# A change to a kernel

A Trainium2 kernel in Tile for eight cores. Each change is traced through the code before it is run; then its result is given, and at the end why.

## The inputs

From the reference program:

~~~python
D_MODEL = 1024
BATCH = 1
SEQ = 512
DEPTH = 2
GRID_W = 64
CTX_LEN = 256
N_MIXERS = 3
Q_BLOCK = 128
ROPE_BASE = 10000.0
NORM_EPS = 1e-6
DIFF_DH = 64
DIFF_HEADS = D_MODEL // (2 * DIFF_DH)
GQA_DH = 128
GQA_HEADS = D_MODEL // GQA_DH
GQA_KV_HEADS = max(GQA_HEADS // 4, 1)
GQA_GROUP = GQA_HEADS // GQA_KV_HEADS
GLA_HEADS = 4
GLA_DK = D_MODEL // 2
GLA_DV = D_MODEL
GLA_DK_H = GLA_DK // GLA_HEADS
GLA_DV_H = GLA_DV // GLA_HEADS
GLA_GATE_RANK = 16
GLA_TAU = 16.0
GLA_CHUNK = 64
FFN_HIDDEN = ((8 * D_MODEL // 3 + 255) // 256) * 256
N_A = len(range(0, DEPTH, N_MIXERS))
N_B = len(range(1, DEPTH, N_MIXERS))
N_C = len(range(2, DEPTH, N_MIXERS))
kernel_name = 'hybrid_diff_gqa_gla_prefix_dit'
~~~

The reference program's inputs, by name, type and shape, before any split over the cores:

~~~text
x: bfloat16 [1, 512, 1024]
c: bfloat16 [1, 1024]
ctx: bfloat16 [1, 256, 1024]
c_ctx: bfloat16 [1024]
ada_w: bfloat16 [2, 1024, 6144]
ada_b: bfloat16 [2, 6144]
norm1_g: bfloat16 [2, 1024]
norm2_g: bfloat16 [2, 1024]
ffn_w_gu: bfloat16 [2, 1024, 5632]
ffn_w_down: bfloat16 [2, 2816, 1024]
diff_w_in: bfloat16 [1, 1024, 3072]
diff_w_out: bfloat16 [1, 1024, 1024]
diff_q_norm: bfloat16 [1, 64]
diff_k_norm: bfloat16 [1, 64]
diff_lambda_q1: bfloat16 [1, 64]
diff_lambda_k1: bfloat16 [1, 64]
diff_lambda_q2: bfloat16 [1, 64]
diff_lambda_k2: bfloat16 [1, 64]
diff_subln: bfloat16 [1, 128]
gqa_w_in: bfloat16 [1, 1024, 1536]
gqa_w_out: bfloat16 [1, 1024, 1024]
gqa_q_norm: bfloat16 [1, 128]
gqa_k_norm: bfloat16 [1, 128]
gla_w_in: bfloat16 [0, 1024, 3072]
gla_gate_w1_fwd: bfloat16 [0, 1024, 16]
gla_gate_w2_fwd: bfloat16 [0, 16, 512]
gla_gate_b_fwd: bfloat16 [0, 512]
gla_gate_w1_bwd: bfloat16 [0, 1024, 16]
gla_gate_w2_bwd: bfloat16 [0, 16, 512]
gla_gate_b_bwd: bfloat16 [0, 512]
gla_out_norm: bfloat16 [0, 256]
gla_w_out: bfloat16 [0, 1024, 1024]
~~~

## The kernel

This version passes the check below.

~~~python
import math
import numpy as np
import concourse.bass as bass
from concourse import mybir
from concourse.kernels.custom_comms.mesh import tile_mesh_einops_device
BF = mybir.dt.bfloat16
FH = mybir.dt.float16
F32 = mybir.dt.float32
ACTF = mybir.ActivationFunctionType
OP = mybir.AluOpType
AX = mybir.AxisListType
GROUPS = [list(range(8))]
ALL = ("core_a", "core_b", "hbm")
EPS = 1e-6
LAMBDA_INIT = 0.2
NM = 32
N = 256
HID = 352
KT = [(0, 128), (128, 128), (256, 96)]
def input_shard_spec():
    return {
        "x": (None, ALL, None),
        "ctx": (None, ALL, None),
        "c": (None, ALL),
        "c_ctx": (ALL,),
        "ada_w": (None, ALL, None),
        "ffn_w_down": (None, ALL, None),
    }
def rope_tables(dh):
    q = dh // 4
    half = dh // 2
    inv = (10000.0 ** (-np.arange(0, half, 2, dtype=np.float32) / np.float32(half))).astype(np.float32)
    tok = np.arange(512)
    tok = tok.reshape(8, 2, 32).transpose(1, 0, 2).reshape(-1)
    cos = np.zeros((128, 512), np.float32)
    sin = np.zeros((128, 512), np.float32)
    for p in range(128):
        d = p % dh
        pos = (tok // 64 if d < half else tok % 64).astype(np.float32)
        ang = pos * inv[(d % half) % q]
        cos[p] = np.cos(ang)
        sign = -1.0 if (d % half) < q else 1.0
        sin[p] = sign * np.sin(ang)
    return cos, sin
def kernel(tc, ins, outs):
    nc = tc.nc
    out = outs[0][0] if len(outs[0].shape) == 3 else outs[0]
    cos0, sin0 = rope_tables(64)
    cos1, sin1 = rope_tables(128)
    tabs = {n: nc.inline_tensor(a, name=n) for n, a in dict(cos0=cos0, sin0=sin0, cos1=cos1, sin1=sin1).items()}
    eye = np.eye(128, dtype=np.float32)
    blk = np.zeros((128, 128), np.float32)
    blk[:64, :64] = 1
    blk[64:, 64:] = 1
    perm = np.zeros((128, 128), np.float32)
    for m in range(128):
        perm[m + 32 if (m % 64) < 32 else m - 32, m] = 1.0
    c16 = nc.inline_tensor(np.concatenate([eye, blk, perm, np.ones((128, 128), np.float32)], 1).astype(np.float16), name="c16")
    cf32 = nc.inline_tensor(np.concatenate([eye, perm], 1), name="cf32")
    def collective(dst, src, pattern, stream, a2a=False):
        kw = {"rearrange" if a2a else "repeat": pattern}
        tile_mesh_einops_device(tc, dst, src, replica_groups=GROUPS, stream=stream, **kw)
    pid = nc.sync.partition_id()
    with tc.sbuf_pool(name="w", bufs=1) as wp, tc.sbuf_pool(name="act", bufs=1) as ap, \
            tc.sbuf_pool(name="tmp", bufs=2) as tp, tc.psum_pool(name="ps", bufs=1) as pp, \
            tc.manual_schedule(engines={mybir.EngineType.PE, mybir.EngineType.Activation, mybir.EngineType.DVE,
                                        mybir.EngineType.Pool, mybir.EngineType.SP}):
        mark = {"pe": None}
        def mm(*a, **k):
            mark["pe"] = nc.tensor.matmul(*a, **k)
        def bank(shape, dt=F32):
            return pp.tile(shape, dt, name="b", tag="b", bufs=4)
        def load(dst, src, gate=True):
            d = nc.sync.dma_start(out=dst, in_=src)
            if gate and mark["pe"] is not None:
                tc.add_manual_dep(d.ins, mark["pe"].ins.name,
                                  mybir.DependencyInfo(mybir.DependencyClass.Sync, mybir.DependencyReason.DATA), reason="prefetch")
        cvec = ap.tile([128, 2], BF, name="cvec")
        with nc.allow_non_contiguous_dma(reason="two short vectors"):
            nc.scalar.dma_start(out=cvec[:, 0:1], in_=ins["c"][:, :].rearrange("o p -> p o"))
            nc.scalar.dma_start(out=cvec[:, 1:2], in_=ins["c_ctx"][:].rearrange("(p o) -> p o", o=1))
        adaA = wp.tile([128, 2048], BF, name="adaA")
        adaB = wp.tile([128, 4096], BF, name="adaB", tag="wd1")
        adaC = wp.tile([128, 6144], BF, name="adaC", tag="gu1")
        nc.sync.dma_start(out=adaA[:], in_=ins["ada_w"][0, :, 0:2048])
        xin = ap.tile([96, 1024], BF, name="xin", tag="mine")
        nc.sync.dma_start(out=xin[0:32, :], in_=ins["ctx"][0])
        nc.sync.dma_start(out=xin[32:96, :], in_=ins["x"][0])
        cst = wp.tile([128, 512], FH, name="cst")
        nc.scalar.dma_start(out=cst[:], in_=c16[:, :])
        ident, blk16, perm16, one16 = (cst[:, i * 128:(i + 1) * 128] for i in range(4))
        vec = wp.tile([128, 128], BF, name="vec")
        nc.vector.memset(vec[:], 0.0)
        vecb = wp.tile([128, 128], BF, name="vecb")
        nc.vector.memset(vecb[:], 0.0)
        nc.scalar.dma_start(out=vecb[0:96, :], in_=ins["ada_b"][:, :].rearrange("l (c f) -> (l c) f", f=128))
        nc.scalar.dma_start(out=vec[0:16, :], in_=ins["norm1_g"][:, :].rearrange("l (c f) -> (l c) f", f=128))
        nc.scalar.preload_act_table_set("natural_log_exp_and_others")
        def ada(l, c):
            if l:
                return adaC[:, c * 128:(c + 1) * 128]
            return adaA[:, c * 128:(c + 1) * 128] if c < 16 else adaB[:, c * 128 - 2048:c * 128 - 1920]
        w0 = wp.tile([128, 8, 3, 128], BF, name="w0")
        for j in range(3):
            load(w0[:, :, j, :], ins["diff_w_in"][0, :, bass.ds(pid * 128 + 1024 * j, 128)].rearrange("(k p) c -> p k c", p=128))
        nc.sync.dma_start(out=vec[16:32, :], in_=ins["norm2_g"][:, :].rearrange("l (c f) -> (l c) f", f=128))
        for j, n in enumerate(["diff_q_norm", "diff_k_norm"]):
            for s in range(2):
                nc.sync.dma_start(out=vec[32 + j:33 + j, 64 * s:64 * s + 64], in_=ins[n][:, :])
        for j, n in enumerate(["diff_subln", "gqa_q_norm", "gqa_k_norm"]):
            nc.sync.dma_start(out=vec[34 + j:35 + j, :], in_=ins[n][:, :])
        tab = {}
        for n in ("cos0", "sin0"):
            tab[n] = tp.tile([128, 512], F32, name=n, tag="qn" if n == "cos0" else "rot")
            load(tab[n][:], tabs[n][:, :])
        lamv = ap.tile([128, 4, 64], BF, name="lamv")
        for j, n in enumerate(["diff_lambda_q1", "diff_lambda_k1", "diff_lambda_q2", "diff_lambda_k2"]):
            load(lamv[:, j, :], ins[n][:, :].to_broadcast([128, 64]))
        cf = wp.tile([128, 256], F32, name="cf")
        load(cf[:], cf32[:, :])
        ce = ap.tile([128, 2], F32, name="ce")
        nc.scalar.activation(ce[:], cvec[:], ACTF.Exp, scale=-1.0)
        nc.vector.tensor_scalar_add(ce[:], ce[:], 1.0)
        nc.vector.reciprocal(ce[:], ce[:])
        cs = ap.tile([128, 2], F32, name="cs")
        nc.vector.tensor_tensor(out=cs[:], in0=ce[:], in1=cvec[:], op=OP.mult)
        ch = ap.tile([128, 4], FH, name="ch")
        nc.vector.tensor_copy(ch[:, 0:2], cs[:])
        nc.vector.tensor_tensor(out=ch[:, 2:4], in0=cs[:], in1=ch[:, 0:2], op=OP.subtract)
        modT = wp.tile([128, 2, 48, 2], F32, name="modT")
        vT = wp.tile([128, 128], F32, name="vT")
        bT = wp.tile([128, 96], F32, name="bT")
        def mod_send(name, pieces):
            n = sum(c1 - c0 for _, c0, c1 in pieces)
            ps = bank([128, 96, 4])
            mine = ap.tile([128, n, 2], F32, name=f"mm{name}")
            every = ap.tile([128, 8, n, 2], F32, name=f"me{name}", tag="ys", bufs=2)
            i = 0
            for l, c0, c1 in pieces:
                for c in range(c0, c1):
                    mm(ps[:, i, :], lhsT=ada(l, c), rhs=ch[:], start=True, stop=True)
                    i += 1
            lo = ap.tile([128, n, 2], F32, name=f"ml{name}")
            nc.vector.tensor_copy(lo[:], ps[:, 0:n, 2:4])
            nc.vector.tensor_tensor(out=mine[:], in0=ps[:, 0:n, 0:2], in1=lo[:], op=OP.add)
            collective(every[:].rearrange("p r a b -> p r (a b)"), mine[:].rearrange("p a b -> p (a b)"), "R p f -> S p R f", "mod")
            return every
        def mod_recv(name, pieces, every):
            i = 0
            for l, c0, c1 in pieces:
                m = c1 - c0
                red = ap.tile([128, m, 2], F32, name=f"mr{name}{l}")
                nc.vector.reduce_sum(red[:], every[:, :, i:i + m, :].rearrange("p r a b -> p a b r"), axis=AX.X)
                nc.vector.tensor_tensor(out=modT[:, l, c0:c1, :], in0=red[:],
                                        in1=bT[:, l * 48 + c0:l * 48 + c1].unsqueeze(2).to_broadcast([128, m, 2]), op=OP.add)
                i += m
        G1 = [wp.tile([128, 8, 2], F32, name=f"G1{l}") for l in range(2)]
        G2 = [wp.tile([128, 8, 2], F32, name=f"G2{l}") for l in range(2)]
        def gain(dst, l, seg, row):
            nc.vector.tensor_scalar_add(dst[:], modT[:, l, seg * 8:seg * 8 + 8, :], 1.0)
            nc.vector.tensor_tensor(out=dst[:], in0=dst[:],
                                    in1=vT[:, row:row + 8].unsqueeze(2).to_broadcast([128, 8, 2]), op=OP.mult)
        pa = [(0, 0, 16)]
        pb = [(0, 16, 48), (1, 0, 48)]
        ea = mod_send("a", pa)
        identb = wp.tile([128, 128], BF, name="identb")
        nc.vector.tensor_copy(identb[:], ident)
        oneb = wp.tile([128, 128], BF, name="oneb")
        nc.vector.memset(oneb[:], 1.0)
        epsc = wp.tile([128, 1], F32, name="epsc")
        nc.vector.memset(epsc[:], EPS)
        xT = [ap.tile([128, 8, NM], F32, name=f"xT{c}") for c in range(3)]
        psx = bank([128, 8, 96], BF)
        for t in range(8):
            nc.tensor.transpose(psx[:, t, :], xin[:, t * 128:(t + 1) * 128], identb[0:96, 0:96])
        for c in range(3):
            (nc.vector.tensor_copy if c else nc.scalar.copy)(xT[c][:], psx[:, :, c * NM:(c + 1) * NM])
        sqs, hs, halls = {}, {}, {}
        def square(c):
            sqs[c] = tp.tile([128, 8, NM], BF, name="sq", tag="sq", bufs=3)
            nc.scalar.activation(sqs[c][:], xT[c][:], ACTF.Square)
        def norm_stats(c):
            ps = bank([128, NM])
            for t in range(8):
                mm(ps[:], lhsT=oneb[:], rhs=sqs[c][:, t, :], start=t == 0, stop=t == 7)
            rs = tp.tile([128, NM], F32, name="rs", tag="rs", bufs=3)
            nc.scalar.activation(rs[:], ps[:], ACTF.Ln, scale=1.0 / 1024, bias=epsc[:])
            nc.scalar.activation(rs[:], rs[:], ACTF.Exp, scale=-0.5)
            return rs
        def norm_gain(c, G):
            k = 1 if c == 0 else 0
            xn = tp.tile([128, 8, NM], F32, name="xn", tag="xn", bufs=3)
            nc.vector.tensor_tensor(out=xn[:], in0=xT[c][:], in1=G[:, :, k:k + 1].to_broadcast([128, 8, NM]), op=OP.mult)
            return xn
        def norm_send(c, l, rs, xn, seg):
            k = 1 if c == 0 else 0
            nc.vector.tensor_tensor(out=xn[:], in0=xn[:], in1=rs[:].unsqueeze(1).to_broadcast([128, 8, NM]), op=OP.mult)
            h = ap.tile([128, 8, NM], FH, name=f"h{c}", tag=f"h{c}", bufs=2)
            nc.vector.tensor_tensor(out=h[:], in0=xn[:], in1=modT[:, l, seg * 8:seg * 8 + 8, k:k + 1].to_broadcast([128, 8, NM]), op=OP.add)
            hall = ap.tile([128, 8, 8, NM], FH, name=f"hall{c}", tag=f"hall{c}", bufs=2)
            collective(hall[:], h[:], "R p t f -> S p t R f", c)
            halls[c] = hall[:].rearrange("p t r f -> p t (r f)")
        for c in range(3):
            square(c)
        rss = [norm_stats(c) for c in range(3)]
        psv = bank([128, 128], BF)
        nc.tensor.transpose(psv[:], vecb[:], identb[:])
        nc.vector.tensor_copy(bT[:], psv[:, 0:96])
        psv = bank([128, 128], BF)
        nc.tensor.transpose(psv[0:128, 0:32], vec[0:32, :], identb[0:32, 0:32])
        nc.vector.tensor_copy(vT[:, 0:32], psv[:, 0:32])
        mod_recv("a", pa, ea)
        gain(G1[0], 0, 1, 0)
        for c in range(3):
            norm_send(c, 0, rss[c], norm_gain(c, G1[0]), 0)
        psv = bank([128, 128], BF)
        nc.tensor.transpose(psv[:], vec[:], identb[:])
        nc.vector.tensor_copy(vT[:], psv[:])
        lp = ap.tile([128, 2, 64], F32, name="lp")
        lamv4 = lamv[:].rearrange("p (a b) f -> p a b f", b=2)
        nc.vector.tensor_tensor(out=lp[:], in0=lamv4[:, :, 0, :], in1=lamv4[:, :, 1, :], op=OP.mult)
        ls = ap.tile([128, 2], F32, name="ls")
        nc.vector.reduce_sum(ls[:], lp[:], axis=AX.X)
        le = ap.tile([128, 2], F32, name="le")
        nc.scalar.activation(le[:], ls[:], ACTF.Exp)
        nlam = ap.tile([128, 1], F32, name="nlam")
        nc.vector.tensor_tensor(out=nlam[:], in0=le[:, 1:2], in1=le[:, 0:1], op=OP.subtract)
        nc.vector.tensor_scalar_add(nlam[:], nlam[:], -LAMBDA_INIT)
        gq = wp.tile([128, 4], F32, name="gq")
        nc.vector.tensor_scalar_mul(gq[:, 0:1], vT[:, 32:33], 0.125)
        nc.vector.tensor_copy(gq[:, 1:2], vT[:, 33:34])
        nc.vector.tensor_scalar_mul(gq[:, 2:3], vT[:, 35:36], 128 ** -0.5)
        nc.vector.tensor_copy(gq[:, 3:4], vT[:, 36:37])
        sg0 = wp.tile([128, 1], F32, name="sg0")
        nc.vector.tensor_scalar_mul(sg0[:], vT[:, 34:35], 1.0 - LAMBDA_INIT)
        gr = wp.tile([128, 4], F32, name="gr")
        nc.vector.stream_shuffle(gr[:, 0:2], gq[:, 0:2], [(i + 16) % 32 for i in range(32)])
        ropes = {}
        def build_rope(l):
            cg = wp.tile([128, 2, 2, N], F32, name=f"rcos{l}")
            sg = wp.tile([128, 2, 2, N], F32, name=f"rsin{l}")
            for j in range(2):
                nc.gpsimd.tensor_scalar_mul(cg[:, :, j, :], tab[f"cos{l}"][:].rearrange("p (a f) -> p a f", a=2), gq[:, 2 * l + j:2 * l + j + 1])
                nc.gpsimd.tensor_scalar_mul(sg[:, :, j, :], tab[f"sin{l}"][:].rearrange("p (a f) -> p a f", a=2), gr[:, 2 * l + j:2 * l + j + 1])
            ropes[l] = (cg, sg)
        build_rope(0)
        wo, gu, wd = {}, {}, {}
        qk16 = {l: ap.tile([128, 3, 2, N], FH, name=f"qk{l}") for l in range(2)}
        kL = ap.tile([128, 3, N], FH, name="kL")
        v16 = {l: ap.tile([128, 6, 128], FH, name=f"v{l}") for l in range(2)}
        st = {}
        def qk_mm(l, c, W):
            ps = bank([128, 2, N])
            j0 = 1 if (l == 1 and c == 0) else 0
            for j in range(j0, 2):
                for t in range(8):
                    mm(ps[:, j, :], lhsT=W[:, t, j, :], rhs=halls[c][:, t, :], start=t == 0, stop=t == 7)
            sq = tp.tile([128, 2, N], FH, name="qsq", tag="qsq")
            nc.scalar.activation(sq[:, j0:, :], ps[:, j0:, :], ACTF.Square, scale=0.125 if l == 0 else 128 ** -0.5)
            rot = qn = None
            if c:
                cg, sg = ropes[l]
                qn = tp.tile([128, 2, N], F32, name="qn", tag="qn")
                rot = tp.tile([128, 2, N], F32, name="rot", tag="rot")
                if l == 0:
                    nc.vector.stream_shuffle(rot[:], ps[:], [(i + 16) % 32 for i in range(32)])
                    nc.vector.tensor_tensor(out=qn[:], in0=ps[:], in1=cg[:, c - 1], op=OP.mult)
                    nc.vector.tensor_tensor(out=rot[:], in0=rot[:], in1=sg[:, c - 1], op=OP.mult)
                    nc.vector.tensor_tensor(out=qn[:], in0=qn[:], in1=rot[:], op=OP.add)
                else:
                    qh = tp.tile([128, 2, N], FH, name="qh", tag="qsq")
                    nc.scalar.copy(qh[:], ps[:])
                    nc.vector.tensor_tensor(out=qn[:], in0=ps[:], in1=cg[:, c - 1], op=OP.mult)
                    rot = (rot, qh)
            st["qk", c] = (ps, sq, j0, rot, qn)
        def v_mm(l, c, W):
            ps = bank([128, 2, 128])
            for i in range(2):
                for t in range(8):
                    mm(ps[:, i, :], lhsT=halls[c][:, t, i * 128:(i + 1) * 128], rhs=W[:, t, 2, :], start=t == 0, stop=t == 7)
            nc.scalar.copy(v16[l][:, 2 * c:2 * c + 2, :], ps[:])
        def qk_post(l, c):
            ps, sq, j0, rot, qn = st.pop(("qk", c))
            pst = bank([128, 2, N])
            mm(pst[:, j0:, :], lhsT=blk16 if l == 0 else one16, rhs=sq[:, j0:, :], start=True, stop=True)
            rs = tp.tile([128, 2, N], F32, name="qrs", tag="qrs")
            nc.scalar.activation(rs[:, j0:, :], pst[:, j0:, :], ACTF.Ln, bias=epsc[:])
            nc.scalar.activation(rs[:, j0:, :], rs[:, j0:, :], ACTF.Exp, scale=-0.5)
            q16 = qk16[l][:, c, :, :]
            if l == 1 and c:
                rot, qh = rot
                psr = bank([128, 2, N])
                mm(psr[:], lhsT=perm16, rhs=qh[:], start=True, stop=True)
                nc.vector.tensor_tensor(out=rot[:], in0=psr[:], in1=ropes[l][1][:, c - 1], op=OP.mult)
                nc.vector.tensor_tensor(out=qn[:], in0=qn[:], in1=rot[:], op=OP.add)
            if l == 0:
                fin = tp.tile([128, N], F32, name="fin", tag="fin")
            for j in range(1, j0 - 1, -1):
                dst = fin[:] if (j == 1 and l == 0) else q16[:, j, :]
                if c == 0:
                    nc.vector.scalar_tensor_tensor(out=dst, in0=ps[:, j, :], scalar=gq[:, 2 * l + j:2 * l + j + 1], in1=rs[:, j, :],
                                                   op0=OP.mult, op1=OP.mult)
                else:
                    nc.vector.tensor_tensor(out=dst, in0=qn[:, j, :], in1=rs[:, j, :], op=OP.mult)
            if l == 0:
                nc.scalar.copy(q16[:, 1, :], fin[:])
                nc.gpsimd.tensor_tensor(out=kL[:, c, :], in0=fin[:], in1=q16[:, 1, :], op=OP.subtract)
        def S(l, c, i):
            chunks = (0,) if (l == 0 and c == 0) else (0, 1, 2)
            ns = len(chunks) * N
            qk = qk16[l]
            subs = 2 if l == 0 else 1
            pss = [pp.tile([128, 1024], F32, name="s", tag="s", bufs=2) for _ in range(subs)]
            qs = slice(i * 128, (i + 1) * 128)
            if l == 0:
                for a in range(0, len(chunks), 2):
                    b = min(a + 2, len(chunks))
                    for hi in range(2):
                        for s in range(2):
                            pr = slice(64 * s, 64 * s + 64)
                            rhs = qk[pr, a:b, 1, :] if hi == 0 else kL[pr, a:b, :]
                            mm(pss[s][:, a * N:b * N].rearrange("p (a f) -> p a f", f=N), lhsT=qk[pr, c, 0, qs], rhs=rhs, start=hi == 0, stop=hi == 1)
            else:
                for a in range(0, len(chunks), 2):
                    b = min(a + 2, len(chunks))
                    mm(pss[0][:, a * N:b * N].rearrange("p (a f) -> p a f", f=N), lhsT=qk[:, c, 0, qs], rhs=qk[:, a:b, 1, :], start=True, stop=True)
            res = []
            for s in range(subs):
                ps = pss[s]
                nm = tp.tile([128, 1], F32, name="nm", tag="nm", bufs=4)
                nc.vector.reduce_max(nm[:], ps[:, 0:ns], axis=AX.X, negate=True)
                P = tp.tile([128, 768], FH, name="P", tag="P", bufs=6)
                L = tp.tile([128, 1], F32, name="L", tag="L", bufs=4)
                nc.scalar.activation(P[:, 0:ns], ps[:, 0:ns], ACTF.Exp, bias=nm[:], accum_out=L[:])
                res.append((P, L))
            st["S", l, c, i] = res, ns
        def T(l, c, i):
            res, ns = st.pop(("S", l, c, i))
            Ds = []
            for s, (P, L) in enumerate(res):
                rl = tp.tile([128, 1], F32, name="rl", tag="rl", bufs=4)
                nc.vector.reciprocal(rl[:], L[:])
                if s == 1:
                    nc.vector.tensor_tensor(out=rl[:], in0=rl[:], in1=nlam[:], op=OP.mult)
                D = tp.tile([128, 128], FH, name="D", tag="D", bufs=4)
                (nc.gpsimd if s == 0 else nc.vector).tensor_scalar_mul(D[:], ident, rl[:])
                Ds.append(D)
            nk = ns // 128
            aT = tp.tile([128, 6, 128], FH, name="aT", tag="aT", bufs=2)
            for k0 in range(0, nk, 3):
                k1 = min(k0 + 3, nk)
                pst = bank([128, 3, 128])
                for j in range(k0, k1):
                    for s in range(len(res)):
                        mm(pst[:, j - k0, :], lhsT=res[s][0][:, j * 128:(j + 1) * 128], rhs=Ds[s][:], start=s == 0, stop=s == len(res) - 1)
                (nc.vector.tensor_copy if k0 == 0 else nc.scalar.copy)(aT[:, k0:k1, :], pst[:, 0:k1 - k0, :])
            st["T", l, c, i] = aT, nk
        def PV(l, c, i):
            aT, nk = st.pop(("T", l, c, i))
            if i == 0:
                st["O", c] = bank([128, N])
            psO = st["O", c]
            for j in range(nk):
                mm(psO[:, i * 128:(i + 1) * 128], lhsT=v16[l][:, j, :], rhs=aT[:, j, :], start=j == 0, stop=j == nk - 1)
        def osq(l, c):
            sq = tp.tile([128, N], BF, name="osq", tag="osq")
            nc.scalar.activation(sq[:], st["O", c][:], ACTF.Square, scale=128 ** -0.5)
            st["osq", c] = sq
        def osend(l, c):
            psO = st.pop(("O", c))
            o = ap.tile([128, N], FH, name=f"o{c}", tag=f"o{c}")
            if l == 0:
                pst = bank([128, N])
                mm(pst[:], lhsT=oneb[:], rhs=st["osq", c][:], start=True, stop=True)
                rs = tp.tile([128, N], F32, name="ors", tag="ors")
                nc.scalar.activation(rs[:], pst[:], ACTF.Ln, bias=epsc[:])
                nc.scalar.activation(rs[:], rs[:], ACTF.Exp, scale=-0.5)
                nc.vector.scalar_tensor_tensor(out=o[:], in0=psO[:], scalar=sg0[:], in1=rs[:], op0=OP.mult, op1=OP.mult)
            else:
                nc.vector.tensor_copy(o[:], psO[:])
            og = ap.tile([128, 8, NM], FH, name=f"og{c}", tag=f"og{c}")
            collective(og[:], o[:].rearrange("p (s f) -> p s f", s=8), "R p S f -> S p R f", c, a2a=True)
            st["og", c] = og
        def residual(c, ps, l, seg):
            k = 1 if c == 0 else 0
            t = tp.tile([128, 8, NM], F32, name="rt", tag="rt", bufs=2)
            nc.vector.tensor_tensor(out=t[:], in0=ps[:], in1=modT[:, l, seg * 8:seg * 8 + 8, k:k + 1].to_broadcast([128, 8, NM]), op=OP.mult)
            nc.vector.tensor_tensor(out=xT[c][:], in0=xT[c][:], in1=t[:], op=OP.add)
        def oproj(l, c):
            g = st.pop(("og", c))
            ps = bank([128, 8, NM])
            for t in range(8):
                for hd in range(8):
                    mm(ps[:, t, :], lhsT=wo[l][:, hd, t * 128:(t + 1) * 128], rhs=g[:, hd, :], start=hd == 0, stop=hd == 7)
            residual(c, ps, l, 2)
            square(c)
        def n2(l, c):
            norm_send(c, l, norm_stats(c), norm_gain(c, G2[l]), 3)
        def n1(c):
            norm_send(c, 1, norm_stats(c), norm_gain(c, G1[1]), 0)
        def up(l, c, kt):
            if kt == 0:
                st["a", c] = ap.tile([128, 3, N], FH, name=f"a{c}", tag=f"a{c}")
            a = st["a", c]
            c0, cn = KT[kt]
            ps = bank([128, 2, N])
            for g in range(2):
                for t in range(8):
                    mm(ps[0:cn, g, :], lhsT=gu[l][:, t, g, c0:c0 + cn], rhs=halls[c][:, t, :], start=t == 0, stop=t == 7)
            sg = tp.tile([128, N], F32, name="sg", tag="sg")
            nc.scalar.activation(sg[0:cn], ps[0:cn, 0, :], ACTF.Exp, scale=-1.0)
            nc.vector.tensor_scalar_add(sg[0:cn], sg[0:cn], 1.0)
            nc.vector.reciprocal(sg[0:cn], sg[0:cn])
            nc.vector.tensor_tensor(out=sg[0:cn], in0=ps[0:cn, 0, :], in1=sg[0:cn], op=OP.mult)
            nc.vector.tensor_tensor(out=a[0:cn, kt, :], in0=sg[0:cn], in1=ps[0:cn, 1, :], op=OP.mult)
        def down(l, c):
            a = st["a", c]
            ys = ap.tile([128, 8, 8, NM], FH, name="ys", tag="ys", bufs=2)
            for t in range(0, 8, 2):
                ps = bank([128, 2, N])
                for u in range(2):
                    for kt, (c0, cn) in enumerate(KT):
                        mm(ps[:, u, :], lhsT=wd[l][0:cn, kt, (t + u) * 128:(t + u + 1) * 128], rhs=a[0:cn, kt, :], start=kt == 0, stop=kt == 2)
                src = ps[:].rearrange("p u (s f) -> p s u f", s=8)
                if t % 4:
                    nc.vector.tensor_copy(ys[:, :, t:t + 2, :], src)
                else:
                    nc.scalar.copy(ys[:, :, t:t + 2, :], src)
            yr = ap.tile([128, 8, 8, NM], FH, name="yr", tag="yr", bufs=2)
            collective(yr[:].rearrange("p r t f -> p r (t f)"), ys[:].rearrange("p s t f -> p s (t f)"), "R p S f -> S p R f", c, a2a=True)
            st["y", c] = yr
        def ysum(l, c):
            yr = st.pop(("y", c))
            ps = bank([128, 8, NM])
            for r in range(8):
                mm(ps[:], lhsT=ident, rhs=yr[:, r, :, :], start=r == 0, stop=r == 7)
            residual(c, ps, l, 5)
            if l == 0:
                square(c)
        def load_wo(l):
            wo[l] = wp.tile([128, 8, 1024], BF, name=f"wo{l}", tag="wo")
            src = ins["diff_w_out" if l == 0 else "gqa_w_out"][0].rearrange("(k p) c -> p k c", p=128)
            for i in range(0, 8, 4):
                load(wo[l][:, i:i + 4, :], src[:, i:i + 4, :])
        def load_gu(l):
            gu[l] = wp.tile([128, 8, 2, HID], BF, name=f"gu{l}", tag=f"gu{l}")
            for g in range(2):
                load(gu[l][:, :, g, :], ins["ffn_w_gu"][l, :, bass.ds(pid * HID + 2816 * g, HID)].rearrange("(k p) c -> p k c", p=128))
        def load_wd(l):
            wd[l] = wp.tile([128, 3, 1024], BF, name=f"wd{l}", tag=f"wd{l}")
            load(wd[l][:, 0:2, :], ins["ffn_w_down"][l, 0:256, :].rearrange("(k p) c -> p k c", p=128))
            load(wd[l][0:96, 2, :], ins["ffn_w_down"][l, 256:352, :])
        qk_mm(0, 0, w0)
        load(adaB[:], ins["ada_w"][0, :, 2048:6144])
        v_mm(0, 0, w0)
        qk_post(0, 0)
        qk_mm(0, 1, w0)
        load(adaC[:], ins["ada_w"][1])
        S(0, 0, 0)
        v_mm(0, 1, w0)
        qk_post(0, 1)
        T(0, 0, 0)
        S(0, 0, 1)
        qk_mm(0, 2, w0)
        load_wo(0)
        T(0, 0, 1)
        PV(0, 0, 0)
        v_mm(0, 2, w0)
        qk_post(0, 2)
        PV(0, 0, 1)
        osq(0, 0)
        eb = mod_send("b", pb)
        osend(0, 0)
        S(0, 1, 0)
        S(0, 1, 1)
        T(0, 1, 0)
        load_gu(0)
        mod_recv("b", pb, eb)
        gain(G2[0], 0, 4, 16)
        gain(G1[1], 1, 1, 8)
        gain(G2[1], 1, 4, 24)
        PV(0, 1, 0)
        oproj(0, 0)
        T(0, 1, 1)
        S(0, 2, 0)
        PV(0, 1, 1)
        osq(0, 1)
        n2(0, 0)
        load_wd(0)
        S(0, 2, 1)
        osend(0, 1)
        T(0, 2, 0)
        PV(0, 2, 0)
        T(0, 2, 1)
        oproj(0, 1)
        PV(0, 2, 1)
        osq(0, 2)
        for n in ("cos1", "sin1"):
            tab[n] = tp.tile([128, 512], F32, name=n, tag="qn" if n == "cos1" else "rot")
            load(tab[n][:], tabs[n][:, :])
        n2(0, 1)
        osend(0, 2)
        up(0, 0, 0)
        psg = bank([128, 2])
        nc.tensor.matmul(psg[:], lhsT=cf[:, 128:256], rhs=gq[:, 2:4], start=True, stop=True)
        nc.vector.tensor_copy(gr[:, 2:4], psg[:])
        up(0, 0, 1)
        oproj(0, 2)
        up(0, 0, 2)
        n2(0, 2)
        load_wo(1)
        w1 = wp.tile([128, 8, 3, 128], BF, name="w1")
        kv = pid // 4
        for j, off in enumerate([pid * 128, kv * 128 + 1024, kv * 128 + 1280]):
            load(w1[:, :, j, :], ins["gqa_w_in"][0, :, bass.ds(off, 128)].rearrange("(k p) c -> p k c", p=128))
        build_rope(1)
        up(0, 1, 0)
        down(0, 0)
        up(0, 1, 1)
        up(0, 1, 2)
        load_gu(1)
        ysum(0, 0)
        up(0, 2, 0)
        n1(0)
        down(0, 1)
        up(0, 2, 1)
        load_wd(1)
        up(0, 2, 2)
        ysum(0, 1)
        qk_mm(1, 0, w1)
        n1(1)
        down(0, 2)
        v_mm(1, 0, w1)
        qk_post(1, 0)
        qk_mm(1, 1, w1)
        v_mm(1, 1, w1)
        ysum(0, 2)
        qk_post(1, 1)
        n1(2)
        dg = None
        qk_mm(1, 2, w1)
        v_mm(1, 2, w1)
        qk_post(1, 2)
        S(1, 1, 0)
        S(1, 1, 1)
        T(1, 1, 0)
        S(1, 2, 0)
        PV(1, 1, 0)
        T(1, 1, 1)
        S(1, 2, 1)
        PV(1, 1, 1)
        osend(1, 1)
        T(1, 2, 0)
        PV(1, 2, 0)
        T(1, 2, 1)
        PV(1, 2, 1)
        osend(1, 2)
        oproj(1, 1)
        n2(1, 1)
        oproj(1, 2)
        n2(1, 2)
        for kt in range(3):
            up(1, 1, kt)
        up(1, 2, 0)
        down(1, 1)
        up(1, 2, 1)
        up(1, 2, 2)
        mine = ap.tile([64, 1024], BF, name="mine", tag="mine")
        every = wp.tile([64, 8, 1024], BF, name="every", tag="wo")
        outr = out.rearrange("(r k i) d -> k i r d", r=8, k=2)
        def final(c):
            pr = slice((c - 1) * 32, c * 32)
            for half in range(2):
                ps = bank([32, 512])
                for t in range(4):
                    nc.tensor.transpose(ps[:, t * 128:(t + 1) * 128], xT[c][:, half * 4 + t, :], cf[:, 0:128])
                (nc.vector.tensor_copy if half else nc.scalar.copy)(mine[pr, half * 512:(half + 1) * 512], ps[:])
            collective(every[pr], mine[pr, :], "R p f -> S p R f", c)
            nc.sync.dma_start(out=outr[c - 1], in_=every[pr])
        ysum(1, 1)
        down(1, 2)
        final(1)
        ysum(1, 2)
        final(2)
~~~

## The check

Each version is built for the chip and then run in the instruction-level simulator with its race detector on. The run must end, and the outputs must be finite and agree with the reference within bounds. A version can fail by a data race, a semaphore race, a deadlock, NaN or inf, wrong values, a read of memory that it has not written, or a refusal by the build. The simulator fills memory that was never written with NaN and refuses most reads of bytes that still belong to an earlier tile. Tile gives a tile its slot at its first write; tiles of one tag take their slots in the order in which the code first writes them, while other ready work may be reordered; a deadlock over slots is found when the kernel is built.

## Change 1, to the kernel above

~~~diff
--- before.py
+++ after.py
@@ -6,6 +6,7 @@
 BF = mybir.dt.bfloat16
 FH = mybir.dt.float16
 F32 = mybir.dt.float32
+FR = mybir.dt.float32r
 ACTF = mybir.ActivationFunctionType
 OP = mybir.AluOpType
 AX = mybir.AxisListType
@@ -77,7 +78,7 @@
                                   mybir.DependencyInfo(mybir.DependencyClass.Sync, mybir.DependencyReason.DATA), reason="prefetch")
         cvec = ap.tile([128, 2], BF, name="cvec")
         with nc.allow_non_contiguous_dma(reason="two short vectors"):
-            nc.scalar.dma_start(out=cvec[:, 0:1], in_=ins["c"][:, :].rearrange("o p -> p o"))
+            nc.sync.dma_start(out=cvec[:, 0:1], in_=ins["c"][:, :].rearrange("o p -> p o"))
             nc.scalar.dma_start(out=cvec[:, 1:2], in_=ins["c_ctx"][:].rearrange("(p o) -> p o", o=1))
         adaA = wp.tile([128, 2048], BF, name="adaA")
         adaB = wp.tile([128, 4096], BF, name="adaB", tag="wd1")
@@ -100,24 +101,11 @@
             if l:
                 return adaC[:, c * 128:(c + 1) * 128]
             return adaA[:, c * 128:(c + 1) * 128] if c < 16 else adaB[:, c * 128 - 2048:c * 128 - 1920]
-        w0 = wp.tile([128, 8, 3, 128], BF, name="w0")
-        for j in range(3):
+        w0 = wp.tile([128, 8, 3, 128], BF, name="w0", tag="w0")
+        def load_w0(j):
             load(w0[:, :, j, :], ins["diff_w_in"][0, :, bass.ds(pid * 128 + 1024 * j, 128)].rearrange("(k p) c -> p k c", p=128))
-        nc.sync.dma_start(out=vec[16:32, :], in_=ins["norm2_g"][:, :].rearrange("l (c f) -> (l c) f", f=128))
-        for j, n in enumerate(["diff_q_norm", "diff_k_norm"]):
-            for s in range(2):
-                nc.sync.dma_start(out=vec[32 + j:33 + j, 64 * s:64 * s + 64], in_=ins[n][:, :])
-        for j, n in enumerate(["diff_subln", "gqa_q_norm", "gqa_k_norm"]):
-            nc.sync.dma_start(out=vec[34 + j:35 + j, :], in_=ins[n][:, :])
-        tab = {}
-        for n in ("cos0", "sin0"):
-            tab[n] = tp.tile([128, 512], F32, name=n, tag="qn" if n == "cos0" else "rot")
-            load(tab[n][:], tabs[n][:, :])
-        lamv = ap.tile([128, 4, 64], BF, name="lamv")
-        for j, n in enumerate(["diff_lambda_q1", "diff_lambda_k1", "diff_lambda_q2", "diff_lambda_k2"]):
-            load(lamv[:, j, :], ins[n][:, :].to_broadcast([128, 64]))
-        cf = wp.tile([128, 256], F32, name="cf")
-        load(cf[:], cf32[:, :])
+        load_w0(0)
+        load_w0(1)
         ce = ap.tile([128, 2], F32, name="ce")
         nc.scalar.activation(ce[:], cvec[:], ACTF.Exp, scale=-1.0)
         nc.vector.tensor_scalar_add(ce[:], ce[:], 1.0)
@@ -163,6 +151,22 @@
         pa = [(0, 0, 16)]
         pb = [(0, 16, 48), (1, 0, 48)]
         ea = mod_send("a", pa)
+        load_w0(2)
+        nc.sync.dma_start(out=vec[16:32, :], in_=ins["norm2_g"][:, :].rearrange("l (c f) -> (l c) f", f=128))
+        for j, n in enumerate(["diff_q_norm", "diff_k_norm"]):
+            for s in range(2):
+                nc.sync.dma_start(out=vec[32 + j:33 + j, 64 * s:64 * s + 64], in_=ins[n][:, :])
+        for j, n in enumerate(["diff_subln", "gqa_q_norm", "gqa_k_norm"]):
+            nc.sync.dma_start(out=vec[34 + j:35 + j, :], in_=ins[n][:, :])
+        tab = {}
+        for n in ("cos0", "sin0"):
+            tab[n] = tp.tile([128, 512], F32, name=n, tag="qn" if n == "cos0" else "rot")
+            load(tab[n][:], tabs[n][:, :])
+        lamv = ap.tile([128, 4, 64], BF, name="lamv")
+        for j, n in enumerate(["diff_lambda_q1", "diff_lambda_k1", "diff_lambda_q2", "diff_lambda_k2"]):
+            load(lamv[:, j, :], ins[n][:, :].to_broadcast([128, 64]))
+        cf = wp.tile([128, 256], F32, name="cf")
+        load(cf[:], cf32[:, :])
         identb = wp.tile([128, 128], BF, name="identb")
         nc.vector.tensor_copy(identb[:], ident)
         oneb = wp.tile([128, 128], BF, name="oneb")
@@ -237,16 +241,15 @@
         nc.vector.stream_shuffle(gr[:, 0:2], gq[:, 0:2], [(i + 16) % 32 for i in range(32)])
         ropes = {}
         def build_rope(l):
-            cg = wp.tile([128, 2, 2, N], F32, name=f"rcos{l}")
-            sg = wp.tile([128, 2, 2, N], F32, name=f"rsin{l}")
+            cg = wp.tile([128, 2, 2, N], F32, name=f"rcos{l}", tag="rcos")
+            sg = wp.tile([128, 2, 2, N], F32, name=f"rsin{l}", tag="rsin")
             for j in range(2):
                 nc.gpsimd.tensor_scalar_mul(cg[:, :, j, :], tab[f"cos{l}"][:].rearrange("p (a f) -> p a f", a=2), gq[:, 2 * l + j:2 * l + j + 1])
                 nc.gpsimd.tensor_scalar_mul(sg[:, :, j, :], tab[f"sin{l}"][:].rearrange("p (a f) -> p a f", a=2), gr[:, 2 * l + j:2 * l + j + 1])
             ropes[l] = (cg, sg)
         build_rope(0)
         wo, gu, wd = {}, {}, {}
-        qk16 = {l: ap.tile([128, 3, 2, N], FH, name=f"qk{l}") for l in range(2)}
-        kL = ap.tile([128, 3, N], FH, name="kL")
+        qk16 = {l: ap.tile([128, 3, 2, N], FH if l else FR, name=f"qk{l}") for l in range(2)}
         v16 = {l: ap.tile([128, 6, 128], FH, name=f"v{l}") for l in range(2)}
         st = {}
         def qk_mm(l, c, W):
@@ -293,18 +296,12 @@
                 mm(psr[:], lhsT=perm16, rhs=qh[:], start=True, stop=True)
                 nc.vector.tensor_tensor(out=rot[:], in0=psr[:], in1=ropes[l][1][:, c - 1], op=OP.mult)
                 nc.vector.tensor_tensor(out=qn[:], in0=qn[:], in1=rot[:], op=OP.add)
-            if l == 0:
-                fin = tp.tile([128, N], F32, name="fin", tag="fin")
-            for j in range(1, j0 - 1, -1):
-                dst = fin[:] if (j == 1 and l == 0) else q16[:, j, :]
-                if c == 0:
-                    nc.vector.scalar_tensor_tensor(out=dst, in0=ps[:, j, :], scalar=gq[:, 2 * l + j:2 * l + j + 1], in1=rs[:, j, :],
+            if c == 0:
+                for j in range(1, j0 - 1, -1):
+                    nc.vector.scalar_tensor_tensor(out=q16[:, j, :], in0=ps[:, j, :], scalar=gq[:, 2 * l + j:2 * l + j + 1], in1=rs[:, j, :],
                                                    op0=OP.mult, op1=OP.mult)
-                else:
-                    nc.vector.tensor_tensor(out=dst, in0=qn[:, j, :], in1=rs[:, j, :], op=OP.mult)
-            if l == 0:
-                nc.scalar.copy(q16[:, 1, :], fin[:])
-                nc.gpsimd.tensor_tensor(out=kL[:, c, :], in0=fin[:], in1=q16[:, 1, :], op=OP.subtract)
+            else:
+                nc.vector.tensor_tensor(out=q16[:], in0=qn[:], in1=rs[:], op=OP.mult)
         def S(l, c, i):
             chunks = (0,) if (l == 0 and c == 0) else (0, 1, 2)
             ns = len(chunks) * N
@@ -315,11 +312,9 @@
             if l == 0:
                 for a in range(0, len(chunks), 2):
                     b = min(a + 2, len(chunks))
-                    for hi in range(2):
-                        for s in range(2):
-                            pr = slice(64 * s, 64 * s + 64)
-                            rhs = qk[pr, a:b, 1, :] if hi == 0 else kL[pr, a:b, :]
-                            mm(pss[s][:, a * N:b * N].rearrange("p (a f) -> p a f", f=N), lhsT=qk[pr, c, 0, qs], rhs=rhs, start=hi == 0, stop=hi == 1)
+                    for s in range(2):
+                        pr = slice(64 * s, 64 * s + 64)
+                        mm(pss[s][:, a * N:b * N].rearrange("p (a f) -> p a f", f=N), lhsT=qk[pr, c, 0, qs], rhs=qk[pr, a:b, 1, :], start=True, stop=True)
             else:
                 for a in range(0, len(chunks), 2):
                     b = min(a + 2, len(chunks))
@@ -343,7 +338,10 @@
                 if s == 1:
                     nc.vector.tensor_tensor(out=rl[:], in0=rl[:], in1=nlam[:], op=OP.mult)
                 D = tp.tile([128, 128], FH, name="D", tag="D", bufs=4)
-                (nc.gpsimd if s == 0 else nc.vector).tensor_scalar_mul(D[:], ident, rl[:])
+                if s == 0:
+                    nc.scalar.activation(D[:], ident, ACTF.Copy, scale=rl[:])
+                else:
+                    nc.vector.tensor_scalar_mul(D[:], ident, rl[:])
                 Ds.append(D)
             nk = ns // 128
             aT = tp.tile([128, 6, 128], FH, name="aT", tag="aT", bufs=2)
@@ -438,98 +436,105 @@
             if l == 0:
                 square(c)
         def load_wo(l):
-            wo[l] = wp.tile([128, 8, 1024], BF, name=f"wo{l}", tag="wo")
+            wo[l] = wp.tile([128, 8, 1024], BF, name=f"wo{l}", tag=f"wo{l}")
             src = ins["diff_w_out" if l == 0 else "gqa_w_out"][0].rearrange("(k p) c -> p k c", p=128)
-            for i in range(0, 8, 4):
-                load(wo[l][:, i:i + 4, :], src[:, i:i + 4, :])
+            for i in range(0, 8, 2):
+                load(wo[l][:, i:i + 2, :], src[:, i:i + 2, :])
         def load_gu(l):
             gu[l] = wp.tile([128, 8, 2, HID], BF, name=f"gu{l}", tag=f"gu{l}")
             for g in range(2):
-                load(gu[l][:, :, g, :], ins["ffn_w_gu"][l, :, bass.ds(pid * HID + 2816 * g, HID)].rearrange("(k p) c -> p k c", p=128))
+                src = ins["ffn_w_gu"][l, :, bass.ds(pid * HID + 2816 * g, HID)].rearrange("(k p) c -> p k c", p=128)
+                for i in range(0, 8, 4):
+                    load(gu[l][:, i:i + 4, g, :], src[:, i:i + 4, :])
         def load_wd(l):
             wd[l] = wp.tile([128, 3, 1024], BF, name=f"wd{l}", tag=f"wd{l}")
             load(wd[l][:, 0:2, :], ins["ffn_w_down"][l, 0:256, :].rearrange("(k p) c -> p k c", p=128))
             load(wd[l][0:96, 2, :], ins["ffn_w_down"][l, 256:352, :])
+        def load_w1():
+            kv = pid // 4
+            w1 = wp.tile([128, 8, 3, 128], BF, name="w1", tag="w0")
+            for j, off in enumerate([pid * 128, kv * 128 + 1024, kv * 128 + 1280]):
+                load(w1[:, :, j, :], ins["gqa_w_in"][0, :, bass.ds(off, 128)].rearrange("(k p) c -> p k c", p=128))
+            return w1
         qk_mm(0, 0, w0)
-        load(adaB[:], ins["ada_w"][0, :, 2048:6144])
+        for h in range(2):
+            load(adaB[:, h * 2048:(h + 1) * 2048], ins["ada_w"][0, :, (h + 1) * 2048:(h + 2) * 2048])
+        for h in range(3):
+            load(adaC[:, h * 2048:(h + 1) * 2048], ins["ada_w"][1, :, h * 2048:(h + 1) * 2048])
         v_mm(0, 0, w0)
+        qk_mm(0, 1, w0)
         qk_post(0, 0)
-        qk_mm(0, 1, w0)
-        load(adaC[:], ins["ada_w"][1])
+        v_mm(0, 1, w0)
         S(0, 0, 0)
-        v_mm(0, 1, w0)
-        qk_post(0, 1)
-        T(0, 0, 0)
-        S(0, 0, 1)
         qk_mm(0, 2, w0)
         load_wo(0)
+        qk_post(0, 1)
+        S(0, 0, 1)
+        v_mm(0, 2, w0)
+        T(0, 0, 0)
+        qk_post(0, 2)
+        PV(0, 0, 0)
+        eb = mod_send("b", pb)
+        load_gu(0)
         T(0, 0, 1)
-        PV(0, 0, 0)
-        v_mm(0, 2, w0)
-        qk_post(0, 2)
+        S(0, 1, 0)
         PV(0, 0, 1)
         osq(0, 0)
-        eb = mod_send("b", pb)
+        load_wd(0)
         osend(0, 0)
-        S(0, 1, 0)
         S(0, 1, 1)
         T(0, 1, 0)
-        load_gu(0)
+        w1 = load_w1()
+        PV(0, 1, 0)
         mod_recv("b", pb, eb)
         gain(G2[0], 0, 4, 16)
         gain(G1[1], 1, 1, 8)
         gain(G2[1], 1, 4, 24)
-        PV(0, 1, 0)
-        oproj(0, 0)
+        S(0, 2, 0)
         T(0, 1, 1)
-        S(0, 2, 0)
         PV(0, 1, 1)
         osq(0, 1)
+        oproj(0, 0)
+        load_wo(1)
+        osend(0, 1)
+        S(0, 2, 1)
+        T(0, 2, 0)
         n2(0, 0)
-        load_wd(0)
-        S(0, 2, 1)
-        osend(0, 1)
-        T(0, 2, 0)
         PV(0, 2, 0)
         T(0, 2, 1)
-        oproj(0, 1)
         PV(0, 2, 1)
         osq(0, 2)
         for n in ("cos1", "sin1"):
             tab[n] = tp.tile([128, 512], F32, name=n, tag="qn" if n == "cos1" else "rot")
             load(tab[n][:], tabs[n][:, :])
+        oproj(0, 1)
+        osend(0, 2)
         n2(0, 1)
-        osend(0, 2)
         up(0, 0, 0)
         psg = bank([128, 2])
         nc.tensor.matmul(psg[:], lhsT=cf[:, 128:256], rhs=gq[:, 2:4], start=True, stop=True)
         nc.vector.tensor_copy(gr[:, 2:4], psg[:])
         up(0, 0, 1)
+        build_rope(1)
         oproj(0, 2)
         up(0, 0, 2)
         n2(0, 2)
-        load_wo(1)
-        w1 = wp.tile([128, 8, 3, 128], BF, name="w1")
-        kv = pid // 4
-        for j, off in enumerate([pid * 128, kv * 128 + 1024, kv * 128 + 1280]):
-            load(w1[:, :, j, :], ins["gqa_w_in"][0, :, bass.ds(off, 128)].rearrange("(k p) c -> p k c", p=128))
-        build_rope(1)
+        load_gu(1)
         up(0, 1, 0)
         down(0, 0)
         up(0, 1, 1)
         up(0, 1, 2)
-        load_gu(1)
         ysum(0, 0)
         up(0, 2, 0)
+        down(0, 1)
+        load_wd(1)
         n1(0)
-        down(0, 1)
         up(0, 2, 1)
-        load_wd(1)
         up(0, 2, 2)
         ysum(0, 1)
+        down(0, 2)
+        n1(1)
         qk_mm(1, 0, w1)
-        n1(1)
-        down(0, 2)
         v_mm(1, 0, w1)
         qk_post(1, 0)
         qk_mm(1, 1, w1)
@@ -537,17 +542,16 @@
         ysum(0, 2)
         qk_post(1, 1)
         n1(2)
-        dg = None
         qk_mm(1, 2, w1)
         v_mm(1, 2, w1)
         qk_post(1, 2)
         S(1, 1, 0)
         S(1, 1, 1)
+        S(1, 2, 0)
         T(1, 1, 0)
-        S(1, 2, 0)
         PV(1, 1, 0)
+        S(1, 2, 1)
         T(1, 1, 1)
-        S(1, 2, 1)
         PV(1, 1, 1)
         osend(1, 1)
         T(1, 2, 0)
@@ -566,7 +570,7 @@
         up(1, 2, 1)
         up(1, 2, 2)
         mine = ap.tile([64, 1024], BF, name="mine", tag="mine")
-        every = wp.tile([64, 8, 1024], BF, name="every", tag="wo")
+        every = wp.tile([64, 8, 1024], BF, name="every", tag="wo0")
         outr = out.rearrange("(r k i) d -> k i r d", r=8, k=2)
         def final(c):
             pr = slice((c - 1) * 32, c * 32)
~~~

### Trace

1. Hunks in order.
- `FR = mybir.dt.float32r` is a new dtype name.
- The DMA for `cvec[:, 0:1]` moves from the scalar queue to sync.
- `w0` gets tag "w0". `load_w0(0)` and `load_w0(1)` stay early; `load_w0(2)` and the loads of `vec`, `tab`, `lamv`, `cf` move after `mod_send("a", pa)`.
- rcos/rsin of both layers share tags. `qk16[0]` becomes FR and `kL` goes.
- `qk_post` writes q and k directly; `fin` goes.
- S of layer 0 uses one matmul per s and chunk pair.
- In T the s == 0 diagonal moves from Pool to ScalarE.
- `wo0` and `wo1` get separate tags, loads are cut into pieces, and `load_w1` shares tag "w0".
- The main sequence is reordered; `every` takes tag "wo0".

2. Moved loads: are the bytes written before their reads? `vec[16:32]` and rows 32 to 36 are loaded after `mod_send("a", pa)`, and the first reader is `nc.tensor.transpose(psv[0:128, 0:32], vec[0:32, :], ...)`, printed later. `w0[:, :, 2, :]` is first read in `v_mm(0, 0, w0)`. `lamv` is read at `lp`, `cos0` in `build_rope(0)`, and `cf` at `psg`. All reads follow the writes in the code, so tracked dependencies order them.

3. The gate: `mark["pe"]` was None there and is now the last matmul of `mod_send("a")`. Can a moved load on SP block what that matmul needs? The matmul needs `adaA` and `ch`, hence `cvec`; those DMAs stand earlier on SP and on the scalar queue. No cycle. `cvec[:, 0:1]` is one bf16 per partition, legal on either queue.

4. FR operands. DVE writes `q16[:, j, :]` with `scalar_tensor_tensor` (one PSUM tensor, one SBUF tensor, one pointer scalar) or `tensor_tensor` from two F32 SBUF tiles, into an FR tile of 4-byte elements. Both matmul operands are `qk[pr, ...]`, FR on both sides. For s = 1 both start at partition 64, an allowed row position with K = 64. The moving size is 2·256 = 512 columns, then 256 for a = 2. Each output stays in one 2 KiB bank: columns 0:512, then 512:768. Those are legal.

5. Do the two row tiles share a bank? `pss[0]` and `pss[1]` are separate tiles of 4096 bytes, two banks each, so no. Each region now has a single matmul with `start=True, stop=True`, replacing the pair of hi and lo. `kL` has no reader left. Scores lose the lo correction, but k is no longer cut to fp16 and q is not either. The Trainium skill does not give the rounding of float32r, so a small doubt over values remains.

6. `nc.vector.tensor_tensor(out=q16[:], in0=qn[:], in1=rs[:], ...)`: shapes are [128,2,256] three times, and c > 0 means j0 = 0, so all of `rs` has been written. In layer 1 with c = 0 the loop writes j = 1 only, as does the Ln/Exp slice. S of layer 1 reads query c in 1, 2 and keys `1` only, so the unwritten q of c = 0 is never read.

7. `nc.scalar.activation(D[:], ident, ACTF.Copy, scale=rl[:])`: scale is a [128,1] SBUF pointer, which ACTIVATE allows, and the Trainium skill's ScalarE page on activation LUTs puts copy in every table set. `rl` comes from DVE, which needs `L` from an earlier Exp on ScalarE. No cycle.

8. Tag "w0": the first write of `w1` comes after `T(0, 1, 0)`. The last read of `w0` is `v_mm(0, 2, w0)`, earlier. The slot frees, and `w1` lives through `v_mm(1, 2, w1)`. Tags rcos/rsin: `build_rope(1)` follows `qk_mm(0, 2)`, the last reader of `ropes[0]`, and needs `gr[:, 2:4]`, copied just before. Tag "wo0": `every` is written in `final`, after `oproj(0, 2)`. `oproj(1, c)` reads `wo1`.

9. Tags qn/rot with two slots: cos0, then qn(0,1), then qn(0,2) on the slot that `build_rope(0)` releases. cos1 comes after `qk_post(0, 1)`. Tag qsq: sq(0,0) and sq(0,1) fill both; `qk_post(0, 0)` reads the first before `qk_mm(0, 2)` writes a third. No stall forever.

10. Tag "s": layer 0 takes both slots per S, released by reduce_max and Exp inside that S. P (6) and L (4): S(0,0,0), S(0,0,1) give 4 and 4; T(0,0,0), T(0,0,1), then S(0,1,0), S(0,1,1) give 4; T(0,1,0), S(0,2,0) gives 4; T(0,1,1), S(0,2,1) gives 4. Layer 1 holds three after S(1,2,0) and three after S(1,2,1). Within bounds.

11. Tag "b", four banks. Would `osend(0, 1)` need its own O bank back? From O1: T(0,1,1) takes two, `oproj(0, 0)` one, then `pst`, the fourth after O1. Strict rotation would wait on O1, which is read after `pst`. But slots come from a free pool, where only the live count matters: O1 and `pst` live, earlier ones read. Elsewhere: `qk_mm(0, 0)` holds one through `qk_mm(0, 1)`; O0 is held across `mod_send("b")` and T(0,0,1). Three at most must be live together, so this closes.

12. Order of names: `halls[0]` is replaced by `n1(0)` after `up(0, 0, 2)`, and `halls[1]` by `n1(1)` after `up(0, 1, 2)`. `qk_mm(1, 0)` follows `n1(0)`. `modT` columns 16 on are written by `mod_recv("b")` before `oproj(0, 0)`; the G2 gains precede `n2(0, 0)`. `adaB`'s halves are 2048:4096 and 4096:6144, adaC's thirds cover 6144, and both precede `mod_send("b")`. `load_gu(1)` and `load_wd(1)`, which reuse those slots, come after it.

13. Space, bytes per partition, 32-byte padding. Weights pool: adaA 4096, wd1 8192, gu1 12288, w0 6144, rcos and rsin 8192, wo0 and wo1 32768, gu0 11264, wd0 6144, small tiles 5120: 94208. Act: hall 24576, ys 10240, yr 8192, qk 9216, a 4608, xT and h 6144, v 3072, o and og 3072, rest 5600: 74720. Tmp: P 9216, qn, rot and qrs 12288, xn 3072, aT 3072, qsq 2048, others 10496: 40192. Total 209120, against about 208 KiB, taken as 212992. It fits by 3872. Growth is 1536. What the collective helper takes is not printed.

14. Weighing: no buffer is read before its writer, no slot cycle appears, and space fits. The riskiest new access is the FR matmul on `qk[pr, c, 0, qs]` at partition 64; it is closed by `FH if l else FR` for both operands and by separate `pss` tiles. Remaining doubts are float32r rounding and unseen collective scratch. The forecast is that it passes.

Verdict before the run: it passes the check (chance of passing: 80 in 100).

### Result

The version passed the check.

## Why change 1 passed

A near version was refused by the build:

~~~text
ValueError: Not enough space for pool "tmp" with 39.25 kb per partition, max_allocated=0 in MemoryType.SB. There was 28.875 kb per partition left
Pool allocated at kernel.py:78
~~~

From that version to this one:

~~~diff
--- before.py
+++ after.py
@@ -102,5 +102,5 @@
                 return adaC[:, c * 128:(c + 1) * 128]
             return adaA[:, c * 128:(c + 1) * 128] if c < 16 else adaB[:, c * 128 - 2048:c * 128 - 1920]
-        w0 = wp.tile([128, 8, 3, 128], BF, name="w0")
+        w0 = wp.tile([128, 8, 3, 128], BF, name="w0", tag="w0")
         def load_w0(j):
             load(w0[:, :, j, :], ins["diff_w_in"][0, :, bass.ds(pid * 128 + 1024 * j, 128)].rearrange("(k p) c -> p k c", p=128))
@@ -242,6 +242,6 @@
         ropes = {}
         def build_rope(l):
-            cg = wp.tile([128, 2, 2, N], F32, name=f"rcos{l}")
-            sg = wp.tile([128, 2, 2, N], F32, name=f"rsin{l}")
+            cg = wp.tile([128, 2, 2, N], F32, name=f"rcos{l}", tag="rcos")
+            sg = wp.tile([128, 2, 2, N], F32, name=f"rsin{l}", tag="rsin")
             for j in range(2):
                 nc.gpsimd.tensor_scalar_mul(cg[:, :, j, :], tab[f"cos{l}"][:].rearrange("p (a f) -> p a f", a=2), gq[:, 2 * l + j:2 * l + j + 1])
@@ -453,7 +453,8 @@
         def load_w1():
             kv = pid // 4
+            w1 = wp.tile([128, 8, 3, 128], BF, name="w1", tag="w0")
             for j, off in enumerate([pid * 128, kv * 128 + 1024, kv * 128 + 1280]):
                 load(w1[:, :, j, :], ins["gqa_w_in"][0, :, bass.ds(off, 128)].rearrange("(k p) c -> p k c", p=128))
-        w1 = wp.tile([128, 8, 3, 128], BF, name="w1")
+            return w1
         qk_mm(0, 0, w0)
         for h in range(2):
@@ -484,5 +485,5 @@
         S(0, 1, 1)
         T(0, 1, 0)
-        load_w1()
+        w1 = load_w1()
         PV(0, 1, 0)
         mod_recv("b", pb, eb)
~~~

The easiest place to break was SBUF space. `wo0` and `wo1` no longer share a slot, which adds 16384 bytes per partition, and `qk16[0]` in FR adds 3072.

The near version shows the limit. Its "tmp" pool wants 39.25 kb and finds 28.875 kb, so it is 10.375 kb (10624 bytes) short. There `w0` and `w1` each held 6144 bytes, and `rcos0`, `rcos1`, `rsin0`, `rsin1` each held 4096.

`tag="w0"` on both weight tiles returns 6144 bytes, and `tag="rcos"` with `tag="rsin"` returns 8192: 14336 in all, leaving 3712 spare. Either saving alone would still be short, by 4480 or 2432 bytes (not run).

Sharing is safe because the lives do not overlap. `v_mm(0, 2, w0)` is written before `load_w1()`, and `qk_mm(0, 2, w0)`, the last reader of `ropes[0]`, before `build_rope(1)`. The rule is Tile's: tiles of one tag share that tag's slots.

On a chip. No chip run of this version is shown, and a pass in the simulator leaves that open.

The trace in hindsight. The forecast was right. Steps 8 and 13 decided it: the shared slots have disjoint lives, and the sum fits. Step 13 is false in one number: "It fits by 3872". The near version's message plus the 14336 bytes saved gives 43904 bytes for a pool of 40192, so 3712 spare. Its pool sums and "Growth is 1536" recount correctly; which 160 bytes are missing is not printed. The pass settles the open doubts: float32r rounding stays within the check's bounds, and the unprinted collective scratch fits. Step 11's free pool of four banks and the P and L counts in step 10 hold. Steps 5, 13 and 14 left unprinted matters open and said so.

To carry over. When a change splits one pool tag into two and widens a dtype, add up every pool in bytes. For each tag newly shared to pay for it, find the old tile's last reader before the new tile's first write.
